# Reassigning the merge stage's gate and output products between the two weight streams, with matching changes at its boundaries with the LRU and retention stages

A Trainium2 kernel in raw Bass, reviewed for correctness before it was run.

## The reference

~~~python
import jax, jax.numpy as jnp
from jax import lax
import numpy as np
D_MODEL = 1024
BATCH = 1
SEQ = 1024
DEPTH = 1
DEC_BATCH = 1
DEC_SEQ = 32
PAST_LEN = 512
CHUNK = 64
D_LRU = 1024
N_LRU_BLOCKS = 8
LRU_BLOCK = D_LRU // N_LRU_BLOCKS
CONV_WIDTH = 4
LRU_C = 8.0
N_RET_HEADS = 8
RET_QK_DIM = 128
RET_V_DIM = 128
D_RET_QK = N_RET_HEADS * RET_QK_DIM
D_RET_V = N_RET_HEADS * RET_V_DIM
ROPE_BASE = 10000.0
N_GROUPS = 4
EXPERTS_PER_GROUP = 8
N_EXPERTS = N_GROUPS * EXPERTS_PER_GROUP
TOP_K = 2
D_EXPERT = 512
MOE_BLOCK = 128
EPS = 1e-6
IN_WIDTHS = (D_LRU, D_LRU, D_RET_QK, D_RET_QK, D_RET_V, D_RET_V, D_MODEL, D_MODEL)
D_IN = sum(IN_WIDTHS)
kernel_name = "hybrid_rglru_retention_hmoe_stream_step"
def rms_norm(x, g):
    xf = x.astype(jnp.float32)
    y = xf * lax.rsqrt(jnp.mean(xf * xf, axis=-1, keepdims=True) + EPS)
    return (y * g.astype(jnp.float32)).astype(x.dtype)
def rope(x, pos):
    half = x.shape[-1] // 2
    inv = jnp.power(ROPE_BASE, -jnp.arange(half, dtype=jnp.float32) / half)
    ang = pos.astype(jnp.float32)[:, None] * inv[None, :]
    cos = jnp.cos(ang)[None, :, None, :]
    sin = jnp.sin(ang)[None, :, None, :]
    x1, x2 = x[..., :half], x[..., half:]
    return jnp.concatenate([x1 * cos - x2 * sin, x1 * sin + x2 * cos], axis=-1)
def lru_scan(a, b, h0):
    b = b.at[:, 0].add(a[:, 0] * h0)
    def comb(l, r):
        return (l[0] * r[0], r[0] * l[1] + r[1])
    _, h = lax.associative_scan(comb, (a, b), axis=1)
    return h
def retention(q, k, v, s0, chunk):
    B, L, H, DK = q.shape
    DV = v.shape[-1]
    nc = L // chunk
    log_g = jnp.log1p(-jnp.power(2.0, -5.0 - jnp.arange(H, dtype=jnp.float32)))
    idx = jnp.arange(chunk, dtype=jnp.float32)
    intra = jnp.exp(log_g[:, None, None] * jnp.abs(idx[:, None] - idx[None, :]))
    q_dec = jnp.exp(log_g[None, :] * (idx[:, None] + 1.0))
    k_dec = jnp.exp(log_g[None, :] * (chunk - 1.0 - idx[:, None]))
    chunk_dec = jnp.exp(log_g * chunk)
    qc = q.reshape(B, nc, chunk, H, DK)
    kc = k.reshape(B, nc, chunk, H, DK)
    vc = v.reshape(B, nc, chunk, H, DV)
    scores = jnp.einsum('bnihd,bnjhd->bnhij', qc, kc) * intra[None, None]
    o_intra = jnp.einsum('bnhij,bnjhe->bnihe', scores, vc)
    kv = jnp.einsum('bnjhd,bnjhe->bnhde', kc * k_dec[None, None, :, :, None], vc)
    def step(s, kv_n):
        return chunk_dec[None, :, None, None] * s + kv_n, s
    s_final, s_in = lax.scan(step, s0, jnp.moveaxis(kv, 1, 0))
    s_in = jnp.moveaxis(s_in, 0, 1)
    o_cross = jnp.einsum('bnihd,bnhde->bnihe', qc * q_dec[None, None, :, :, None], s_in)
    return (o_intra + o_cross).reshape(B, L, H, DV), s_final
def head_group_norm(o, g):
    mu = jnp.mean(o, axis=-1, keepdims=True)
    var = jnp.mean(jnp.square(o - mu), axis=-1, keepdims=True)
    return (o - mu) * lax.rsqrt(var + EPS) * g.astype(jnp.float32).reshape(N_RET_HEADS, RET_V_DIM)
def mixer(xn, pos, conv_state, lru_h0, ret_s0, chunk, w_in, conv_w, conv_b, lru_wa, lru_ba,
          lru_wx, lru_bx, lru_lambda, ret_gn_g, w_lru_o, w_ret_o, w_out):
    B, L, _ = xn.shape
    dt = xn.dtype
    f32 = jnp.float32
    split_idx = [int(s) for s in np.cumsum(IN_WIDTHS)[:-1]]
    proj = xn @ w_in
    lx, lg, q, k, v, rg, ga, gb = jnp.split(proj, split_idx, axis=-1)
    xp = jnp.concatenate([conv_state.astype(lx.dtype), lx], axis=1)
    xc = conv_b + sum(xp[:, j:j + L] * conv_w[j] for j in range(CONV_WIDTH))
    new_conv = xp[:, -(CONV_WIDTH - 1):]
    xb = xc.reshape(B, L, N_LRU_BLOCKS, LRU_BLOCK)
    r = jax.nn.sigmoid((jnp.einsum('blnc,ncd->blnd', xb, lru_wa).reshape(B, L, D_LRU) + lru_ba).astype(f32))
    i = jax.nn.sigmoid((jnp.einsum('blnc,ncd->blnd', xb, lru_wx).reshape(B, L, D_LRU) + lru_bx).astype(f32))
    log_a = -LRU_C * r * jax.nn.softplus(-lru_lambda.astype(f32))
    a = jnp.exp(log_a)
    mult = jnp.sqrt(-jnp.expm1(2.0 * log_a))
    mult = jnp.where((pos == 0)[None, :, None], 1.0, mult)
    hs = lru_scan(a, mult * i * xc.astype(f32), lru_h0.astype(f32))
    new_h = hs[:, -1]
    y_lru = (jax.nn.gelu(lg.astype(f32)) * hs).astype(dt) @ w_lru_o
    qh = rope(q.reshape(B, L, N_RET_HEADS, RET_QK_DIM).astype(f32), pos)
    kh = rope(k.reshape(B, L, N_RET_HEADS, RET_QK_DIM).astype(f32), pos) * (RET_QK_DIM ** -0.5)
    vh = v.reshape(B, L, N_RET_HEADS, RET_V_DIM).astype(f32)
    o, new_s = retention(qh, kh, vh, ret_s0.astype(f32), chunk)
    o = head_group_norm(o, ret_gn_g).reshape(B, L, D_RET_V)
    y_ret = (jax.nn.silu(rg.astype(f32)) * o).astype(dt) @ w_ret_o
    merged = jax.nn.sigmoid(ga.astype(f32)) * y_lru.astype(f32) + jax.nn.sigmoid(gb.astype(f32)) * y_ret.astype(f32)
    out = merged.astype(dt) @ w_out
    return out, new_conv, new_h, new_s
def hier_moe(x, w_rg, b_rg, w_re, b_re, w_gate, w_up, w_down):
    T = x.shape[0]
    dt = x.dtype
    f32 = jnp.float32
    g_logits = (x @ w_rg).astype(f32) + b_rg.astype(f32)
    g_prob = jax.nn.softmax(g_logits, axis=-1)
    _, grp = lax.top_k(g_logits, 1)
    g_top = jnp.take_along_axis(g_prob, grp, axis=1)[:, 0]
    e_logits = ((x @ w_re).astype(f32) + b_re.astype(f32)).reshape(T, N_GROUPS, EXPERTS_PER_GROUP)
    sel = jnp.take_along_axis(e_logits, grp[:, :, None], axis=1)[:, 0]
    e_prob = jax.nn.softmax(sel, axis=-1)
    topv, topi = lax.top_k(e_prob, TOP_K)
    topv = topv / jnp.sum(topv, axis=-1, keepdims=True)
    gate = g_top[:, None] * topv
    eid = grp * EXPERTS_PER_GROUP + topi
    A = T * TOP_K
    flat_e = eid.reshape(A)
    flat_tok = jnp.repeat(jnp.arange(T, dtype=jnp.int32), TOP_K)
    flat_w = gate.reshape(A)
    order = jnp.argsort(flat_e, stable=True)
    se = flat_e[order]
    counts = jnp.bincount(flat_e, length=N_EXPERTS)
    padded = (counts + MOE_BLOCK - 1) // MOE_BLOCK * MOE_BLOCK
    pad_end = jnp.cumsum(padded)
    pad_start = pad_end - padded
    start = jnp.cumsum(counts) - counts
    dest = pad_start[se] + jnp.arange(A, dtype=jnp.int32) - start[se]
    nb = (A + N_EXPERTS * (MOE_BLOCK - 1) + MOE_BLOCK - 1) // MOE_BLOCK
    P = nb * MOE_BLOCK
    row_tok = jnp.zeros((P,), jnp.int32).at[dest].set(flat_tok[order])
    row_w = jnp.zeros((P,), f32).at[dest].set(flat_w[order])
    block_e = jnp.minimum(jnp.searchsorted(pad_end, jnp.arange(nb) * MOE_BLOCK, side='right'), N_EXPERTS - 1)
    xbuf = x[row_tok].reshape(nb, MOE_BLOCK, x.shape[1])
    def block_fn(args):
        xb, e = args
        h = jax.nn.silu((xb @ w_gate[e]).astype(f32)) * (xb @ w_up[e]).astype(f32)
        return h.astype(dt) @ w_down[e]
    ybuf = lax.map(block_fn, (xbuf, block_e)).reshape(P, x.shape[1])
    out = jnp.zeros((T, x.shape[1]), f32).at[row_tok].add(ybuf.astype(f32) * row_w[:, None])
    return out.astype(dt)
def run_trunk(x, pos, conv_s, lru_s, ret_s, chunk, norm_mix_g, w_in, conv_w, conv_b, lru_wa, lru_ba,
              lru_wx, lru_bx, lru_lambda, ret_gn_g, w_lru_o, w_ret_o, w_out, norm_ffn_g,
              w_router_group, b_router_group, w_router_expert, b_router_expert,
              w_exp_gate, w_exp_up, w_exp_down, norm_final_g):
    B, L, D = x.shape
    convs, lrus, rets = [], [], []
    h = x
    for l in range(DEPTH):
        mix, c_new, h_new, s_new = mixer(
            rms_norm(h, norm_mix_g[l]), pos, conv_s[l], lru_s[l], ret_s[l], chunk,
            w_in[l], conv_w[l], conv_b[l], lru_wa[l], lru_ba[l], lru_wx[l], lru_bx[l],
            lru_lambda[l], ret_gn_g[l], w_lru_o[l], w_ret_o[l], w_out[l])
        h = h + mix
        ffn = hier_moe(rms_norm(h, norm_ffn_g[l]).reshape(B * L, D), w_router_group[l], b_router_group[l],
                       w_router_expert[l], b_router_expert[l], w_exp_gate[l], w_exp_up[l], w_exp_down[l])
        h = h + ffn.reshape(B, L, D)
        convs.append(c_new)
        lrus.append(h_new)
        rets.append(s_new)
    y = rms_norm(h, norm_final_g)
    return y, jnp.stack(convs), jnp.stack(lrus), jnp.stack(rets)
def setup_inputs(seed: int = 0) -> dict:
    key = jax.random.key(seed)
    ks = jax.random.split(key, 32)
    f32 = jnp.float32
    nrm = lambda k, shape, s: jax.random.normal(k, shape, f32) * s
    u = jax.random.uniform(ks[12], (DEPTH, D_LRU), f32, 0.9 ** (1.0 / LRU_C), 0.999 ** (1.0 / LRU_C))
    return {
        'x_prompt': nrm(ks[0], (BATCH, SEQ, D_MODEL), 1.0),
        'x_sample': nrm(ks[1], (DEC_BATCH, DEC_SEQ, D_MODEL), 1.0),
        'cache_conv': nrm(ks[2], (DEPTH, DEC_BATCH, CONV_WIDTH - 1, D_LRU), 1.0),
        'state_lru': nrm(ks[3], (DEPTH, DEC_BATCH, D_LRU), 0.5),
        'state_ret': nrm(ks[4], (DEPTH, DEC_BATCH, N_RET_HEADS, RET_QK_DIM, RET_V_DIM), 0.3),
        'norm_mix_g': 1.0 + nrm(ks[5], (DEPTH, D_MODEL), 0.02),
        'w_in': nrm(ks[6], (DEPTH, D_MODEL, D_IN), D_MODEL ** -0.5),
        'conv_w': nrm(ks[7], (DEPTH, CONV_WIDTH, D_LRU), CONV_WIDTH ** -0.5),
        'conv_b': nrm(ks[8], (DEPTH, D_LRU), 0.02),
        'lru_wa': nrm(ks[9], (DEPTH, N_LRU_BLOCKS, LRU_BLOCK, LRU_BLOCK), LRU_BLOCK ** -0.5),
        'lru_ba': nrm(ks[10], (DEPTH, D_LRU), 0.02),
        'lru_wx': nrm(ks[11], (DEPTH, N_LRU_BLOCKS, LRU_BLOCK, LRU_BLOCK), LRU_BLOCK ** -0.5),
        'lru_bx': nrm(ks[13], (DEPTH, D_LRU), 0.02),
        'lru_lambda': jnp.log(u) - jnp.log1p(-u),
        'ret_gn_g': 1.0 + nrm(ks[14], (DEPTH, D_RET_V), 0.02),
        'w_lru_o': nrm(ks[15], (DEPTH, D_LRU, D_MODEL), D_LRU ** -0.5),
        'w_ret_o': nrm(ks[16], (DEPTH, D_RET_V, D_MODEL), D_RET_V ** -0.5),
        'w_out': nrm(ks[17], (DEPTH, D_MODEL, D_MODEL), D_MODEL ** -0.5),
        'norm_ffn_g': 1.0 + nrm(ks[18], (DEPTH, D_MODEL), 0.02),
        'w_router_group': nrm(ks[19], (DEPTH, D_MODEL, N_GROUPS), D_MODEL ** -0.5),
        'b_router_group': nrm(ks[20], (DEPTH, N_GROUPS), 0.01),
        'w_router_expert': nrm(ks[21], (DEPTH, D_MODEL, N_EXPERTS), D_MODEL ** -0.5),
        'b_router_expert': nrm(ks[22], (DEPTH, N_EXPERTS), 0.01),
        'w_exp_gate': nrm(ks[23], (DEPTH, N_EXPERTS, D_MODEL, D_EXPERT), D_MODEL ** -0.5),
        'w_exp_up': nrm(ks[24], (DEPTH, N_EXPERTS, D_MODEL, D_EXPERT), D_MODEL ** -0.5),
        'w_exp_down': nrm(ks[25], (DEPTH, N_EXPERTS, D_EXPERT, D_MODEL), D_EXPERT ** -0.5),
        'norm_final_g': 1.0 + nrm(ks[26], (D_MODEL,), 0.02),
    }
def reference(x_prompt, x_sample, cache_conv, state_lru, state_ret, norm_mix_g, w_in, conv_w, conv_b,
              lru_wa, lru_ba, lru_wx, lru_bx, lru_lambda, ret_gn_g, w_lru_o, w_ret_o, w_out, norm_ffn_g,
              w_router_group, b_router_group, w_router_expert, b_router_expert,
              w_exp_gate, w_exp_up, w_exp_down, norm_final_g):
    B, L, _ = x_prompt.shape
    DB, DL, _ = x_sample.shape
    pos_p = jnp.arange(L, dtype=jnp.int32)
    conv0 = jnp.zeros((DEPTH, B, CONV_WIDTH - 1, D_LRU), x_prompt.dtype)
    lru0 = jnp.zeros((DEPTH, B, D_LRU), jnp.float32)
    ret0 = jnp.zeros((DEPTH, B, N_RET_HEADS, RET_QK_DIM, RET_V_DIM), jnp.float32)
    y_prompt, conv_prompt, lru_prompt, ret_prompt = run_trunk(
        x_prompt, pos_p, conv0, lru0, ret0, CHUNK, norm_mix_g, w_in, conv_w, conv_b, lru_wa, lru_ba,
        lru_wx, lru_bx, lru_lambda, ret_gn_g, w_lru_o, w_ret_o, w_out, norm_ffn_g,
        w_router_group, b_router_group, w_router_expert, b_router_expert,
        w_exp_gate, w_exp_up, w_exp_down, norm_final_g)
    pos_s = PAST_LEN + jnp.arange(DL, dtype=jnp.int32)
    y_sample, conv_sample, lru_sample, ret_sample = run_trunk(
        x_sample, pos_s, cache_conv, state_lru, state_ret, DL, norm_mix_g, w_in, conv_w, conv_b,
        lru_wa, lru_ba, lru_wx, lru_bx, lru_lambda, ret_gn_g, w_lru_o, w_ret_o, w_out, norm_ffn_g,
        w_router_group, b_router_group, w_router_expert, b_router_expert,
        w_exp_gate, w_exp_up, w_exp_down, norm_final_g)
    return (y_prompt, y_sample, conv_prompt, lru_prompt, ret_prompt, conv_sample, lru_sample, ret_sample)
_drawn_inputs = setup_inputs
def setup_inputs(seed=0):
    import zlib
    import numpy as np
    out = dict(_drawn_inputs(seed))
    spreads = {}
    factors = {'lru_ba': 8.0,
     'lru_bx': 7.033,
     'ret_gn_g': 3.101,
     'b_router_group': 5.128,
     'b_router_expert': 4.013,
     'norm_final_g': 2.79}
    for name, (base, spread) in spreads.items():
        noise = np.random.default_rng([zlib.crc32(name.encode()), seed]).standard_normal(out[name].shape)
        drawn = base * np.exp(spread * noise) if base else spread * noise
        out[name] = __import__('jax').numpy.asarray(drawn.astype(out[name].dtype))
    for name, factor in factors.items():
        out[name] = (out[name] * factor).astype(out[name].dtype)
    return out
~~~

## The kernel before

This version passed the check below.

Parts that the change does not touch are left out, as marked.

~~~python
from contextlib import ExitStack
import numpy as np
import concourse.bass as bass
from concourse import mybir
F32 = mybir.dt.float32
F32R = mybir.dt.float32r
U32 = mybir.dt.uint32
I32 = mybir.dt.int32
ALU = mybir.AluOpType
ACT = mybir.ActivationFunctionType
AX = mybir.AxisListType
ds = bass.ds
P = 128
D = 1024
KD = D // P
SEQ = 1024
DEC = 32
PAST = 512
T = SEQ + DEC
NT = SEQ // P
NTILE = NT + 1
CT = 3
CW = T // CT
CONV = 4
PAD = CONV - 1
XP = PAD + SEQ + PAD + DEC
XC = XP - PAD
S0 = SEQ + PAD
CHUNK = 64
HEADS = 8
GROUPS = 4
PER_GROUP = 8
E = GROUPS * PER_GROUP
FE = 512
KF = FE // P
CHUNK_W = 4 * FE
SLOTS = 96
ROUT = GROUPS + E
EPS = 1e-6
BIG = 3.0e38
PR_GMIX, PR_CONVW, PR_CONVB, PR_BA, PR_BX, PR_LAM, PR_GN, PR_LRU, PR_CACHE = 0, 8, 40, 48, 56, 64, 72, 80, 88
PR_N = 112
ST_CONVP, ST_CONVS, ST_LRUP, ST_LRUS = 0, 24, 48, 56
ST_N = 64
TB_COS = 0
TB_SIN = TB_COS + T
TB_MASK = TB_SIN + T
TB_QDEC = TB_MASK + HEADS * P
TB_KDEC = TB_QDEC + HEADS * P
TB_KDECS = TB_KDEC + HEADS
TB_GT = TB_KDECS + HEADS
TB_GS = TB_GT + HEADS
TB_N = TB_GS + HEADS
CN_ID = 0
CN_TRI = CN_ID + P
CN_ONE = CN_TRI + P
CN_IOTA = CN_ONE + P
CN_TOK = CN_IOTA + P
CN_N = CN_TOK + NTILE
NOWHERE = float(1 << 20)
LOG_TERMS = 9
# ... lines 62 to 108 left out
class Mixer:
    def __init__(self, nc, ctx, R):
        self.nc, self.passed = nc, R.passed
        sb = lambda n, s, d=F32: ctx.enter_context(nc.sbuf_tensor(n, s, d))
        sem = lambda n: R.spend(ctx.enter_context(nc.semaphore(f"job_{n}")))
# ... lines 114 to 127 left out
    def bank_set(self, ctx, s):
        return [ctx.enter_context(self.nc.psum_tensor(f"job_ps{s}{c}", [P, 512], F32)) for c in range(CT)]
class Jobs:
    def __init__(self, M, before):
        self.M, self.before = M, before
    def load(self, sp, s, turn, src):
        M, turn = self.M, turn + self.before
        if not (isinstance(turn, int) and turn == 0):
            wait_alone(sp, M.split_done[s], turn, M.passed)
        sp.dma_start(M.w_raw[s][:], src.rearrange("(k p) n -> p k n", p=P)).then_inc(M.raw_in[s], 16)
    def split(self, pool, s, turn):
        M, turn = self.M, turn + self.before
        pool.wait_ge(M.raw_in[s], turn * 16 + 16)
        if not (isinstance(turn, int) and turn == 0):
            wait_alone(pool, M.tile_done[s], turn * CT, M.passed)
        pool.tensor_copy(M.w_hi[s][:], M.w_raw[s][:]).then_inc(M.hi_done[s], 1)
        pool.wait_ge(M.hi_done[s], turn + 1)
        pool.tensor_tensor(M.w_lo[s][:], M.w_raw[s][:], M.w_hi[s][:].bitcast(F32),
                           ALU.subtract).then_inc(M.split_done[s], 1)
    def column(self, pe, s, turn, c, x_hi, x_lo, before_k=lambda k: None):
        M, turn = self.M, turn + self.before
        pe.wait_ge(M.split_done[s], turn + 1)
        if not (isinstance(turn, int) and turn == 0):
            pe.wait_ge(M.tile_free[s], turn * CT + (c + 1 - CT))
        cols = slice(c * CW, (c + 1) * CW)
        out = M.psum[s][c][:, 0:CW]
# ... lines 154 to 158 left out
        mm.then_inc(M.tile_done[s], 1)
    def product(self, pe, s, turn, x_hi, x_lo, after=lambda c: None):
        for c in range(CT):
            self.column(pe, s, turn, c, x_hi, x_lo)
            after(c)
    def tile_ready(self, eng, s, turn, c):
        eng.wait_ge(self.M.tile_done[s], (turn + self.before) * CT + c + 1)
    def tile_taken(self, eng, s, turn, c):
        eng.wait_ge(self.M.tile_free[s], (turn + self.before) * CT + c + 1)
    def taken(self, eng, s, turn):
        eng.wait_ge(self.M.tile_free[s], (turn + self.before) * CT + CT)
class Programs:
    def __init__(self, sync, gpsimd, tensor, scalar, vector):
        self.sync, self.gpsimd, self.tensor, self.scalar, self.vector = sync, gpsimd, tensor, scalar, vector
def normalise(nc, A, R, J, following):
    M = J.M
    RING = 4
    with ExitStack() as ctx:
        sb = lambda n, s, d=F32: ctx.enter_context(nc.sbuf_tensor(n, s, d))
        sem = lambda n: R.spend(ctx.enter_context(nc.semaphore(n)))
# ... lines 179 to 187 left out
        pt = [[ctx.enter_context(nc.psum_tensor(f"pt{b}{n}", [P, 4, P], F32)) for n in range(2)] for b in range(2)]
        pp = ctx.enter_context(nc.psum_tensor("pp", [P, 512], F32))
# ... lines 190 to 205 left out
        with nc.Block() as block:
            @block.sync
            def _(sp):
                def load(t):
                    b = t % RING
                    if t >= RING:
# ... lines 212 to 236 left out
            def _(act):
                act.wait_ge(eps_done, 1)
                def hi(t):
                    for m in range(2):
                        act.wait_ge(turned, 2 * t + m + 1)
                        act.activation(M.xn_hi[:, 4 * m:4 * m + 4, cols(t)], pt[t % 2][m][:, :, 0:n_rows(t)],
                                       ACT.Copy).then_inc(hi_done, 1)
                for t in range(NTILE):
                    b, n = t % RING, n_rows(t)
# ... lines 246 to 324 left out
def lru(nc, keep, A, R, J, following):
    M = J.M
    with ExitStack() as ctx:
        sb = lambda n, s, d=F32: ctx.enter_context(nc.sbuf_tensor(n, s, d))
        sem = lambda n: R.spend(keep.enter_context(nc.semaphore(f"lru_{n}")))
        psum = M.psum
        pg = [ctx.enter_context(nc.psum_tensor(f"lru_pg{g}", [P, 512], F32)) for g in range(2)]
# ... lines 332 to 354 left out
        CG = XC // CT
        CONV_STEPS = 5
        CHAIN_STEPS = 8
        LAST = KD - 1
        w_in = A["w_in"][0]
    def sync(sp):
        def gates(n):
            if n:
                sp.wait_ge(gate_done, n * (2 * CT))
            for g, name in enumerate(("lru_wa", "lru_wx")):
                sp.dma_start(wg[:, g, :], A[name][0, n, :, :]).then_inc(wg_in, 16)
        def load(s, n):
            J.load(sp, s, n, w_in[:, n * P + s * D:n * P + s * D + P] if n < KD else following[s])
        gates(0)
# ... lines 369 to 378 left out
    def tensor(pe):
        def gates(n, c):
# ... lines 381 to 383 left out
            for g in range(2):
                if n or c:
                    pe.wait_ge(gate_free[g], n * CT + c)
                pe.matmul(pg[g][:, 0:CG], wg[:, g, :], xc[:, c * CG:(c + 1) * CG],
                          start=True, stop=True).then_inc(gate_done, 1)
# ... lines 389 to 395 left out
    def scalar(act):
        def conv_input(n):
# ... lines 398 to 401 left out
            for c in range(CT):
# ... lines 403 to 405 left out
                if hi - lo < CW:
                    ins = act.activation(xp[:, PAD + S0:XP], psum[0][c][:, hi - lo:CW], ACT.Copy)
                ins.then_inc(M.tile_free[0], 1)
        def gelu(n):
            if n >= 2:
                act.wait_ge(u_done, n - 1)
            for c in range(CT):
                J.tile_ready(act, 1, n, c)
                act.activation(gl[n % 2][:, c * CW:(c + 1) * CW], psum[1][c][:, 0:CW],
                               ACT.Gelu_apprx_tanh).then_inc(M.tile_free[1], 1)
        def sigmoids(n):
            for c in range(CT):
                for g, (dst, bias) in enumerate(((r, PR_BA), (ig[n % 2], PR_BX))):
                    act.wait_ge(gate_done, n * (2 * CT) + 2 * c + g + 1)
                    act.activation(dst[:, c * CG:(c + 1) * CG], pg[g][:, 0:CG], ACT.Sigmoid,
                                   bias=R.par[:, n + bias:n + bias + 1]).then_inc(gate_free[g], 1)
        def decay(n):
            act.wait_ge(gate_free[0], n * CT + CT)
            if n:
                act.wait_ge(u_done, n)
# ... lines 426 to 439 left out
    def vector(dve):
        stage = R.stage[:].rearrange("p (j n) -> p j n", n=KD)
        def conv(n):
            st = Steps(dve, conv_step, n * CONV_STEPS)
            J.taken(dve, 0, n)
            if n:
                dve.wait_ge(gate_done, n * (2 * CT))
            w = lambda j: R.par[:, n + PR_CONVW + KD * j:n + PR_CONVW + KD * j + 1]
            st.link(dve.tensor_scalar(xc[:], xp[:, 0:XC], w(0), R.par[:, n + PR_CONVB:n + PR_CONVB + 1],
# ... lines 449 to 458 left out
        def mult(n):
# ... lines 460 to 462 left out
            dve.wait_ge(xc_done, n + 1)
            dve.wait_ge(gate_free[1], n * CT + CT)
            ch.did(dve.tensor_tensor(mu[:], a[:], a[:], ALU.mult))
            ch.link(dve.tensor_tensor(x[:], x[:], xc[:], ALU.mult))
# ... lines 467 to 502 left out
    p.u_hi_free, p.u_lo_free, p.late_k, p.after_first_gate = u_hi_free, u_lo_free, range(KD), lambda act: None
    return p
def merge(nc, keep, A, R, J, tag, gate_col, w_out_name, src, dst, following, before, pe_between=lambda pe, c: None,
          entry=None):
    M = J.M
    with ExitStack() as ctx:
        sb = lambda n, s, d=F32: ctx.enter_context(nc.sbuf_tensor(f"{tag}_{n}", s, d))
        sem = lambda n: R.spend(keep.enter_context(nc.semaphore(f"{tag}_{n}")))
        psum = M.psum
        u_hi = sb("u_hi", [P, KD, T], F32R)
        u_lo = sb("u_lo", [P, KD, T], F32R)
        sg, old = M.gate, M.spare
        u_hi_done = sem("u_hi_done")
        u_split = sem("u_split")
        m_done = sem("m_done")
        m_step = sem("m_step")
        m_stored = [sem(f"m_stored{b}") for b in range(2)]
        old_in = sem("old_in")
        w_gate = A["w_in"][0][:, gate_col * D:(gate_col + 1) * D]
        w_out = A[w_out_name][0]
    def all_stored(eng):
        for b in range(2):
            eng.wait_ge(m_stored[b], 16 * KD // 2)
    def sync(sp):
        def load(s, j):
            if j < KD:
                J.load(sp, s, j, (w_gate, w_out)[s][:, j * P:(j + 1) * P])
            elif following:
                J.load(sp, s, j, following[s])
        def load_old(j):
            if src is not None:
                sp.dma_start(old[:], src[j]).then_inc(old_in, 16)
        load(0, 1)
        load(1, 1)
        load(0, 2)
        if entry:
            entry(sp)
        load_old(0)
        for j in range(KD):
            if j:
                load(0, j + 2) if j + 2 <= KD else None
                load(1, j + 1)
            if j == KD - 2 and not following:
                sp.wait_ge(u_split, KD)
                for k in range(KD):
                    sp.dma_start(R.u[:, k * D:(k + 1) * D], A["w_out"][0][k * P:(k + 1) * P, :]).then_inc(R.w_out_in, 16)
            sp.wait_ge(m_done, j * CT + CT)
            sp.dma_start(dst[j], sg[j % 2][:]).then_inc(m_stored[j % 2], 16)
            if j + 1 < KD:
                load_old(j + 1)
    def gpsimd(pool):
        J.split(pool, 0, 1)
        for j in range(1, KD):
            if j + 1 < KD or following:
                J.split(pool, 0, j + 1)
            J.split(pool, 1, j)
        if following:
            J.split(pool, 1, KD)
    def tensor(pe):
        def split_of(k):
            pe.wait_ge(u_split, k + 1)
        J.product(pe, 0, 1, M.xn_hi, M.xn_lo, lambda c: pe_between(pe, c))
        for j in range(KD):
            J.column(pe, 1, j, 0, u_hi, u_lo, before_k=split_of if j == 0 else lambda k: None)
            for c in range(1, CT):
                J.column(pe, 1, j, c, u_hi, u_lo)
            if j + 2 < KD or (following and j + 2 == KD):
                J.product(pe, 0, j + 2, M.xn_hi, M.xn_lo)
    def scalar(act):
        def sigmoid(j):
            if j >= 2:
                act.wait_ge(m_stored[j % 2], 16 * (j // 2))
            for c in range(CT):
                J.tile_ready(act, 0, j, c)
                act.activation(sg[j % 2][:, c * CW:(c + 1) * CW], psum[0][c][:, 0:CW],
                               ACT.Sigmoid).then_inc(M.tile_free[0], 1)
        sigmoid(0)
        before.after_first_gate(act)
        for k in range(KD):
            before.u_hi_free(act, k)
            act.activation(u_hi[:, k, :], M.u[:, k, :], ACT.Copy).then_inc(u_hi_done, 1)
        for j in range(1, KD):
            sigmoid(j)
    def u_lo_part(dve, ks):
        for k in ks:
            before.u_lo_free(dve, k)
            dve.wait_ge(u_hi_done, k + 1)
            dve.tensor_tensor(u_lo[:, k, :], M.u[:, k, :], u_hi[:, k, :].bitcast(F32),
                              ALU.subtract).then_inc(u_split, 1)
    def vector(dve):
        u_lo_part(dve, before.late_k)
        for j in range(KD):
            m = sg[j % 2]
            for c in range(CT):
                cols = slice(c * CW, (c + 1) * CW)
                J.tile_taken(dve, 0, j, c)
                J.tile_ready(dve, 1, j, c)
                ins = dve.tensor_tensor(m[:, cols], psum[1][c][:, 0:CW], m[:, cols], ALU.mult)
                if src is None:
                    ins.then_inc(M.tile_free[1], 1)
                    J.tile_taken(dve, 1, j, c)
                    dve.sem_inc(m_done, 1)
                    continue
                ins.then_inc(M.tile_free[1], 1)
                J.tile_taken(dve, 1, j, c)
                if c == 0:
                    dve.wait_ge(old_in, j * 16 + 16)
                dve.tensor_tensor(m[:, cols], m[:, cols], old[:, cols], ALU.add).then_inc(m_done, 1)
    p = Programs(sync, gpsimd, tensor, scalar, vector)
    p.u_lo_part, p.all_stored = u_lo_part, all_stored
    p.last_product = lambda eng: J.tile_ready(eng, 1, KD - 1, CT - 1)
    return p
class Turns:
    ORDER = (("o", 0), ("o", 1), ("o", 2), ("vt", 0), ("vt", 1), ("vt", 2), ("ot", 0), ("ot", 1), ("kt", 0),
             ("ot", 2), ("kt", 1), ("kt", 2), ("kv", 0), ("kv", 1), ("kv", 2), ("sc", 0), ("sc", 1), ("sc", 2))
    def __init__(self, nc, ctx, keep, R):
        self.passed = R.passed
        self.bank = [ctx.enter_context(nc.psum_tensor(f"ret_turn{b}", [P, 4, P], F32)) for b in range(2)]
        self.free = [R.spend(keep.enter_context(nc.semaphore(f"ret_turn_free{b}"))) for b in range(2)]
        self.done = {s: R.spend(keep.enter_context(nc.semaphore(f"ret_{s}_done"))) for s, c in self.ORDER if c == 0}
    def at(self, kind, h, stage, c):
        have = {"first": ("vt", "kt", "sc", "kv"), "loop": self.done, "last": ("o", "ot")}
        places = lambda k: [(s, x, i % 2) for i, (s, x) in enumerate(self.ORDER) if s in have[k]]
        mine = places(kind)
        n = next(i for i, (s, x, _) in enumerate(mine) if (s, x) == (stage, c))
        bank = mine[n][2]
        before = sum(b == bank for _, _, b in mine[:n])
        if kind != "first":
            before += sum(b == bank for _, _, b in places("first"))
            before = (h - 1) * sum(b == bank for _, _, b in places("loop")) + before
        return bank, before
    def claim(self, pe, kind, h, stage, c):
        b, before = self.at(kind, h, stage, c)
        if not (isinstance(before, int) and before == 0):
            wait_alone(pe, self.free[b], before, self.passed)
        return self.bank[b]
    def ready(self, eng, kind, h, head, stage, c):
        wait_alone(eng, self.done[stage], head * 3 + c + 1, self.passed)
        b, _ = self.at(kind, h, stage, c)
        return self.bank[b], self.free[b]
    def taken(self, eng, kind, h, stage):
        for c in (1, 2):
            b, before = self.at(kind, h, stage, c)
# ... lines 646 to 648 left out
def retention(nc, keep, A, R, J, out_prompt, out_sample, following, earlier):
    M = J.M
    with ExitStack() as ctx:
        sb = lambda n, s, d=F32: ctx.enter_context(nc.sbuf_tensor(f"ret_{n}", s, d))
        sem = lambda n: R.spend(keep.enter_context(nc.semaphore(f"ret_{n}")))
# ... lines 654 to 656 left out
        k_f = sb("k_features", [P, T])
        v_f = sb("v_features", [P, T])
        half = sb("rotary_half", [P, T])
        tb = sb("tables", [P, TB_N])
# ... lines 661 to 676 left out
        stats_step = sem("stats_step")
        state_step = sem("state_step")
        scored = sem("scored")
        centred = sem("centred")
        sd_out = sem("sd_out")
        on_done = sem("on_done")
        u_done = sem("u_done")
        stored = sem("state_stored")
        w_in = A["w_in"][0]
        STATE_STEPS = NT + 1
        STATS_STEPS = 2 * NTILE + 1
        ROPE_STEPS = 7
        cols = lambda t: slice(t * P, (t + 1) * P) if t < NT else slice(SEQ, T)
        rows = lambda t: P if t < NT else DEC
        one = lambda ap: ap.rearrange("p o t -> p (o t)")
    def turn_to(pe, kind, step, stage, c, src, out_free):
        bank = turns.claim(pe, kind, step, stage, c)
        for t in tiles_of(c):
            n = rows(t)
            if out_free:
                ins = pe.transpose(bank[0:n, t % 4, :], src[:, cols(t)], R.ident[:])
            else:
                ins = pe.transpose(bank[:, t % 4, 0:n], src[0:n, t, :], R.ident[0:n, 0:n])
        ins.then_inc(turns.done[stage], 1)
    def sync(sp):
        def loads(h):
            for n, col in enumerate((4, 3, 2, 5)):
                J.load(sp, n % 2, h * 2 + n // 2, w_in[:, ds(h * P + col * D, P)])
        def store(h):
            sp.wait_ge(state_step, h * STATE_STEPS + STATE_STEPS)
            sp.dma_start(out_prompt[ds(h, 1)].rearrange("o d e -> (o d) e"), state[:, NT, :]).then_inc(stored, 16)
            sp.dma_start(out_sample[ds(h, 1)].rearrange("o d e -> (o d) e"), state[:, 0, :]).then_inc(stored, 16)
        J.load(sp, 0, 1, w_in[:, 2 * D:2 * D + P])
        earlier.last_product(sp)
        sp.dma_start(tb[:], A["const_tables"]).then_inc(table_in, 16)
        sp.dma_start(s_in[:], A["state_ret"][0, 0].rearrange("h d e -> d h e")).then_inc(table_in, 16)
        J.load(sp, 1, 1, w_in[:, 5 * D:5 * D + P])
        with sp.Fori(0, HEADS - 1) as h:
            loads(h + 1)
            store(h)
        for s in range(2):
            J.load(sp, s, HEADS * 2, following[s])
        store(HEADS - 1)
    def gpsimd(pool):
        with pool.Fori(0, HEADS) as h:
            for n in range(2, 6):
                J.split(pool, n % 2, h * 2 + n // 2)
    def tensor(pe):
        def output(kind, step, head, c):
# ... lines 726 to 729 left out
            for t in tiles_of(c):
                n = rows(t)
                out = bank[0:n, t % 4, :]
                ins = pe.matmul(out, pt[0:n, t, 0:n], v_t[0:n, t, :], start=True, stop=(t == 0))
                if 0 < t < NT:
                    ins = pe.matmul(out, q_f[:, cols(t)], state[:, t, :], start=False, stop=True)
                if t == NT:
                    ins = pe.matmul(out, q_f[:, cols(t)], one(s_in[:, ds(head, 1), :]),
                                    start=False, stop=True)
            ins.then_inc(turns.done["o"], 1)
        def out_turned(kind, step, head, c):
            if c == 0:
                pe.wait_ge(on_done, head + 1)
            turn_to(pe, kind, step, "ot", c, on, False)
        def v_turned(kind, h, c):
            if c == 0:
                J.taken(pe, 0, h * 2)
            turn_to(pe, kind, h, "vt", c, v_f, True)
        def k_turned(kind, h, c):
            if c == 0:
                pe.wait_ge(k_rot, h + 1)
            turn_to(pe, kind, h, "kt", c, k_f, True)
        def score(kind, h, c):
            if c == 0:
                pe.wait_ge(q_rot, h + 1)
            bank = turns.claim(pe, kind, h, "sc", c)
            for t in tiles_of(c):
                n = rows(t)
                ins = pe.matmul(bank[0:n, t % 4, 0:n], k_f[:, cols(t)], q_f[:, cols(t)],
                                start=True, stop=True)
            ins.then_inc(turns.done["sc"], 1)
        def state_share(kind, h, c):
            if c == 0:
                turns.taken(pe, kind, h, "vt")
                turns.taken(pe, kind, h, "kt")
            bank = turns.claim(pe, kind, h, "kv", c)
            for t in tiles_of(c):
# ... lines 767 to 769 left out
        def step_of(kind, h):
            def behind_q(c):
                if kind == "loop":
                    if c == 1:
                        out_turned(kind, h, h - 1, 1)
                    else:
                        out_turned(kind, h, h - 1, c)
                if c == 1:
# ... lines 778 to 788 left out
            J.product(pe, 1, h * 2, M.xn_hi, M.xn_lo, lambda c: v_turned(kind, h, c))
            J.product(pe, 0, h * 2 + 1, M.xn_hi, M.xn_lo, behind_q)
            J.product(pe, 1, h * 2 + 1, M.xn_hi, M.xn_lo, behind_gate)
        step_of("first", 0)
        pe.wait_ge(table_in, 32)
        with pe.Fori(1, HEADS) as h:
            step_of("loop", h)
        J.product(pe, 0, HEADS * 2, M.xn_hi, M.xn_lo, lambda c: output("last", HEADS, HEADS - 1, c))
    def last_turned(pe, c):
        if c == 1:
# ... lines 799 to 805 left out
    def scalar(act):
        def take(s, turn, dst, func, after=lambda c: None):
            for c in range(CT):
                J.tile_ready(act, s, turn, c)
                act.activation(dst[:, c * CW:(c + 1) * CW], psum[s][c][:, 0:CW], func).then_inc(M.tile_free[s], 1)
                after(c)
        def step_of(kind, h):
            def take_v_t(c):
                bank, free = turns.ready(act, kind, h, h, "vt", c)
                ts = tiles_of(c)
                n = rows(ts[0])
                act.activation(v_t[0:n, ts[0]:ts[-1] + 1, :], bank[0:n, 0:len(ts), :], ACT.Copy).then_inc(free, 1)
                if kind == "loop" and c == 1:
                    deviation(act, h - 1)
            def earlier(stage, steps=3):
                if kind == "loop":
                    act.wait_ge(turns.done[stage], h * 3)
            earlier("vt")
            take(0, h * 2, v_f, ACT.Copy)
            earlier("sc")
            earlier("o")
            take(1, h * 2, k_f, ACT.Copy, take_v_t)
            take(0, h * 2 + 1, q_f, ACT.Copy)
            earlier("kv")
            if kind == "first":
                act.wait_ge(table_in, 32)
            for c in range(3):
                bank, free = turns.ready(act, kind, h, h, "kt", c)
                ts = tiles_of(c)
                n = rows(ts[0])
                dec = tb[0:n, ds(h + (TB_KDEC if c < 2 else TB_KDECS), 1)]
                act.activation(k_t[0:n, ts[0]:ts[-1] + 1, :], bank[0:n, 0:len(ts), :], ACT.Copy,
                               scale=dec).then_inc(free, 1)
            if kind == "loop":
                act.wait_ge(u_done, h * 3)
            take(1, h * 2 + 1, srg, ACT.Silu)
        earlier.last_product(act)
        earlier.all_stored(act)
        act.wait_ge(init, 1)
        step_of("first", 0)
        with act.Fori(1, HEADS) as h:
            step_of("loop", h)
    def vector(dve):
        def centre(kind, step, head):
# ... lines 850 to 870 left out
        def gated(kind, step, head):
            J.taken(dve, 1, head * 2 + 1)
            for c in range(3):
# ... lines 874 to 881 left out
                dve.sem_inc(free, 1)
        def rotate(st, x, s, turn, done):
            J.taken(dve, s, turn)
            st.did(dve.tensor_tensor(half[64:128, :], x[0:64, :], tb[0:64, TB_SIN:TB_SIN + T], ALU.mult))
# ... lines 886 to 964 left out
def out_proj(nc, A, R, H, merged, xf_rows, h_rows):
    with ExitStack() as ctx:
        sb = lambda n, s, d=F32: ctx.enter_context(nc.sbuf_tensor(f"op_{n}", s, d))
        sem = lambda n: ctx.enter_context(nc.semaphore(f"op_{n}"))
        ps = lambda n, s: ctx.enter_context(nc.psum_tensor(f"op_{n}", s, F32))
        XR = 3
# ... lines 971 to 1005 left out
        with nc.Block() as block:
# ... lines 1007 to 1056 left out
            def _(pe):
                def project(t, half):
# ... lines 1059 to 1070 left out
                    mm.then_inc(out_done[half], 1)
                def turn(t):
                    b, n = t % 2, rows(t)
                    pe.wait_ge(xf_done, t + 1)
# ... lines 1075 to 1101 left out
            def _(act):
                def split(t):
                    b, n = t % 2, rows(t)
                    act.wait_ge(m_in[b], 16 * (t // 2) + 16)
                    if t >= 2:
                        act.wait_ge(out_done[1], t - 1)
                    act.activation(m_hi[b][:, :, 0:n], m_raw[b][:, :, 0:n], ACT.Copy).then_inc(m_hi_done, 1)
                def norm(t):
                    b, n = t % 2, rows(t)
# ... lines 1111 to 1122 left out
                    for m in range(2):
                        act.wait_ge(turned, t * 2 + m + 1)
                        act.activation(xf_t[:, 4 * m:4 * m + 4, 0:n], pt[m][:, :, 0:n], ACT.Copy).then_inc(xf_t_done, 1)
                    act.wait_ge(logit_done, t + 1)
                    act.activation(H.logits[0:n, t, :], pl[0:n, :], ACT.Copy).then_inc(logit_out, 1)
                def weights(ks):
                    act.wait_ge(R.w_out_in, 16 * KD)
                    for k in ks:
                        act.activation(w_hi[:, k, :], w_raw[k], ACT.Copy).then_inc(w_hi_done, 1)
                act.wait_ge(init, 1)
                weights(range(0, 3))
# ... lines 1134 to 1139 left out
            def _(dve):
                def split(t):
                    b, n = t % 2, rows(t)
                    dve.wait_ge(m_hi_done, t + 1)
# ... lines 1144 to 1174 left out
class Router:
    def __init__(self, nc, ctx, R, H):
        sb = lambda n, s, d=F32: ctx.enter_context(nc.sbuf_tensor(f"rt_{n}", s, d))
        sem = lambda n: ctx.enter_context(nc.semaphore(f"rt_{n}"))
# ... lines 1179 to 1209 left out
        bank = ctx.enter_context(nc.psum_tensor("rt_bank", [P, 512], F32))
# ... lines 1211 to 1315 left out
        def scalar(act):
            act.wait_ge(st_turned, 1)
            act.activation(H.small[:], pst, ACT.Copy).then_inc(self.st_out, 1)
            act.wait_ge(g_in, 1)
            act.activation(g_exp[:], g_exp[:], ACT.Exp).then_inc(exp_out, 1)
            act.wait_ge(d_in, 1)
            act.activation(ratio[:], ratio[:], ACT.Exp).then_inc(exp_out, 1)
        def scalar_weights(act):
            act.wait_ge(w_turned, 1)
            act.activation(H.w_slot[:], pw, ACT.Copy).then_inc(self.weights_out, 1)
            act.wait_ge(self.weights_out, 1)
        def tensor_weights(pe):
# ... lines 1328 to 1352 left out
class Chunks:
    RAW = 8
    SPLIT = 3
    ORDER = [(e, c) for s in range(E + 1)
             for e, cs in ((s, range(4)), (s - 1, (4, 5))) if 0 <= e < E for c in cs]
    AT = {ec: n for n, ec in enumerate(ORDER)}
# ... lines 1359 to 1361 left out
def experts(nc, A, R, H, xf_rows, h_rows, outs):
    with ExitStack() as ctx:
        sb = lambda n, s, d=F32: ctx.enter_context(nc.sbuf_tensor(f"ex_{n}", s, d))
        sem = lambda n: ctx.enter_context(nc.semaphore(f"ex_{n}"))
        ps = lambda n, s: ctx.enter_context(nc.psum_tensor(f"ex_{n}", s, F32))
        SPLIT, RAW, AT, N_CHUNKS = Chunks.SPLIT, Chunks.RAW, Chunks.AT, len(Chunks.ORDER)
# ... lines 1368 to 1370 left out
        XE, ROWS = 2, 4
# ... lines 1372 to 1389 left out
        LAST = E - 1
        router = Router(nc, ctx, R, H)
        osem = lambda n: ctx.enter_context(nc.semaphore(f"ov_{n}"))
# ... lines 1393 to 1404 left out
        fsem = lambda n: ctx.enter_context(nc.semaphore(f"fi_{n}"))
# ... lines 1406 to 1414 left out
        LAST_FIRST = [NT] + list(range(NT))
# ... lines 1416 to 1431 left out
        with nc.Block() as block:
# ... lines 1433 to 1470 left out
            def _(pool):
                def load(e):
                    b = e % XE
                    if e >= XE:
# ... lines 1475 to 1625 left out
            def _(act):
                def hi(e, c):
                    n = AT[e, c]
                    act.wait_ge(H.raw_in[n % RAW], 16 * (n // RAW) + 16)
                    if n >= SPLIT:
                        act.wait_ge(used, n - SPLIT + 1)
                    act.activation(w_hi[n % SPLIT][:], H.raw[n % RAW], ACT.Copy).then_inc(hi_done, 1)
                def x_part(e):
                    for m in range(2):
                        act.wait_ge(x_turned, 2 * e + m + 1)
                        act.activation(x_hi[:, 4 * m:4 * m + 4, :], px[m][:, :, 0:SLOTS], ACT.Copy).then_inc(x_hi_done, 1)
                def h_part(e):
                    act.wait_ge(h_turned, e + 1)
                    act.activation(h_hi[:], ph[:, :, 0:SLOTS], ACT.Copy).then_inc(h_hi_done, 1)
                def silu(e):
                    act.wait_ge(used, AT[e, 1] + 1)
# ... lines 1642 to 1681 left out
                def each(i):
                    def body(t, g, n):
                        act.wait_ge(ov_gu_done, g * 2)
                        for m in range(2):
                            act.wait_ge(ov_x_turned, g * 2 + m + 1)
                            act.activation(ov_x_t[:, 4 * m:4 * m + 4, 0:n], px[m][:, :, 0:n], ACT.Copy).then_inc(ov_x_out, 1)
                        act.wait_ge(ov_gu_done, g * 2 + 1)
                        act.wait_ge(ov_hid_done, g)
                        act.activation(sil[0:n, :], pg[0:n, :], ACT.Silu).then_inc(ov_silu_done, 1)
                        act.wait_ge(ov_h_turned, g + 1)
                        act.wait_ge(ov_y_done, g * 2)
                        act.activation(ov_hid_t[:, :, 0:n], ph[:, :, 0:n], ACT.Copy).then_inc(ov_h_out, 1)
                    over_tiles(act, i, body)
                start_at_one(act, (ov_x_out, 2), (ov_silu_done, 1), (ov_h_out, 1))
# ... lines 1696 to 1777 left out
class Resident:
    def __init__(self, nc, ctx):
        sb = lambda n, s, d=F32: ctx.enter_context(nc.sbuf_tensor(n, s, d))
        self.passed = ctx.enter_context(nc.semaphore("passed"))
# ... lines 1782 to 1788 left out
        self.w_out_in = ctx.enter_context(nc.semaphore("w_out_in"))
        self.lam_neg = sb("lam_neg", [P, 8])
        self.lam_pos = sb("lam_pos", [P, 8])
    def spend(self, sem):
        self.spent.append(sem)
        return sem
class Routed:
    def __init__(self, nc, ctx, R):
        sb = lambda n, s, d=F32: ctx.enter_context(nc.sbuf_tensor(f"h_{n}", s, d))
        self.more = sb("raw_more", [P, 4 * CHUNK_W])
        self.raw = [x[:, c * CHUNK_W:(c + 1) * CHUNK_W] for x in (R.u, self.more) for c in range(4)]
        self.raw_in = [ctx.enter_context(nc.semaphore(f"raw_in{c}")) for c in range(Chunks.RAW)]
# ... lines 1801 to 1805 left out
        self.w_over = sb("w_over", [P, NTILE, E])
        self.over = sb("over", [1, E + 1], I32)
def trunk_kernel(nc, A, outs):
    y_prompt, y_sample, conv_p, lru_p, ret_p, conv_s, lru_s, ret_s = outs
    merged_lru = nc.dram_tensor("merged_lru", (KD, P, T), F32).ap()
    merged = nc.dram_tensor("merged", (KD, P, T), F32).ap()
    h_rows = nc.dram_tensor("h_rows", (T, D), F32).ap()
    xf_rows = nc.dram_tensor("xf_rows", (T, D), F32).ap()
    with ExitStack() as ctx:
        R = Resident(nc, ctx)
        with ExitStack() as mixer:
            M = Mixer(nc, mixer, R)
            block = lambda name, col=0: A[name][0][:, col * D:col * D + P]
            normalise(nc, A, R, Jobs(M, 0), (block("w_in", 0), block("w_in", 1)))
            M.psum.append(M.bank_set(mixer, 1))
            ru = lru(nc, mixer, A, R, Jobs(M, 0), (block("w_in", 6), block("w_lru_o")))
            ml = merge(nc, mixer, A, R, Jobs(M, KD), "ml", 6, "w_lru_o", None, merged_lru,
                       (block("w_in", 4), block("w_in", 3)), ru)
            rt = retention(nc, mixer, A, R, Jobs(M, 2 * KD), ret_p[0, 0], ret_s[0, 0],
                           (block("w_in", 7), block("w_ret_o")), ml)
            mr = merge(nc, mixer, A, R, Jobs(M, 2 * KD + 2 * HEADS), "mr", 7, "w_ret_o", merged_lru, merged, None, rt,
                       rt.last_turned, rt.spare_free)
            rt.next_split = mr.u_lo_part
            stages = (ru, ml, rt, mr)
            with nc.Block() as program:
                @program.sync
                def _(sp):
                    for stage in stages:
                        stage.sync(sp)
                    rt.all_stored(sp)
                    mr.all_stored(sp)
                @program.gpsimd
                def _(pool):
                    for stage in stages:
                        stage.gpsimd(pool)
# ... lines 1841 to 1852 left out
        H = Routed(nc, ctx, R)
        out_proj(nc, A, R, H, merged, xf_rows, h_rows)
        experts(nc, A, R, H, xf_rows, h_rows, (y_prompt, y_sample, conv_p, lru_p, conv_s, lru_s))
_INS = ["x_prompt", "x_sample", "cache_conv", "state_lru", "state_ret", "norm_mix_g", "w_in", "conv_w", "conv_b",
        "lru_wa", "lru_ba", "lru_wx", "lru_bx", "lru_lambda", "ret_gn_g", "w_lru_o", "w_ret_o", "w_out", "norm_ffn_g",
        "w_router_group", "b_router_group", "w_router_expert", "b_router_expert", "w_exp_gate", "w_exp_up",
        "w_exp_down", "norm_final_g"]
_OUTS = [(1, SEQ, D), (1, DEC, D), (1, 1, PAD, D), (1, 1, D), (1, 1, HEADS, P, P),
         (1, 1, PAD, D), (1, 1, D), (1, 1, HEADS, P, P)]
def kernel(**inputs):
# ... lines 1863 to 1871 left out
    for name, a in [(n, inputs[n]) for n in _INS] + [("w_chunks", chunks), ("const_tables", tables), ("const_small", small)]:
        a = _np.ascontiguousarray(a)
        arrays[f"in_{name}"] = a
        A[name] = nc.dram_tensor(f"in_{name}", a.shape, mybir.dt.from_np(a.dtype), kind="ExternalInput").ap()
    outs = [nc.dram_tensor(f"out_{i}", shape, F32, kind="ExternalOutput").ap() for i, shape in enumerate(_OUTS)]
# ... lines 1877 to 1880 left out
~~~

## The change

The mixer feeds its projections through two weight streams, each with its own raw, high and low buffers and three PSUM banks. The merge stage ran two consecutive gate products on stream 0 at its start, so the second had to wait for its weights to be split. The change keeps gate 0 on stream 0, moves the later gates to stream 1 and puts the output products on stream 0, so that consecutive products alternate streams. The prefetched blocks and retention's first value product take the slots that this numbering gives them, and the final output product of the last merge stays on stream 1.

~~~diff
--- before.py
+++ after.py
@@ -522,27 +522,30 @@
         w_out = A[w_out_name][0]
     def all_stored(eng):
         for b in range(2):
             eng.wait_ge(m_stored[b], 16 * KD // 2)
+    gate_at = lambda j: (1, j - 1) if j else (0, 0)
+    out_at = lambda j: (0, j + 1) if j < KD - 1 or following else (1, KD - 1)
     def sync(sp):
-        def load(s, j):
+        def load_gate(j):
             if j < KD:
-                J.load(sp, s, j, (w_gate, w_out)[s][:, j * P:(j + 1) * P])
+                J.load(sp, *gate_at(j), w_gate[:, j * P:(j + 1) * P])
             elif following:
-                J.load(sp, s, j, following[s])
+                J.load(sp, 1, j - 1, following[j - KD])
+        def load_out(j):
+            J.load(sp, *out_at(j), w_out[:, j * P:(j + 1) * P])
         def load_old(j):
             if src is not None:
                 sp.dma_start(old[:], src[j]).then_inc(old_in, 16)
-        load(0, 1)
-        load(1, 1)
-        load(0, 2)
+        load_out(0)
+        load_gate(2)
+        load_out(1)
         if entry:
             entry(sp)
         load_old(0)
         for j in range(KD):
-            if j:
-                load(0, j + 2) if j + 2 <= KD else None
-                load(1, j + 1)
+            load_gate(j + 3) if j + 3 <= KD + 1 else None
+            load_out(j + 2) if j + 2 < KD else None
             if j == KD - 2 and not following:
                 sp.wait_ge(u_split, KD)
                 for k in range(KD):
                     sp.dma_start(R.u[:, k * D:(k + 1) * D], A["w_out"][0][k * P:(k + 1) * P, :]).then_inc(R.w_out_in, 16)
@@ -550,33 +553,35 @@
             sp.dma_start(dst[j], sg[j % 2][:]).then_inc(m_stored[j % 2], 16)
             if j + 1 < KD:
                 load_old(j + 1)
     def gpsimd(pool):
-        J.split(pool, 0, 1)
-        for j in range(1, KD):
-            if j + 1 < KD or following:
-                J.split(pool, 0, j + 1)
-            J.split(pool, 1, j)
-        if following:
-            J.split(pool, 1, KD)
+        for j in range(KD):
+            J.split(pool, *out_at(j))
+            if j + 2 < KD:
+                J.split(pool, *gate_at(j + 2))
+            elif following:
+                J.split(pool, 1, j + 1)
     def tensor(pe):
         def split_of(k):
             pe.wait_ge(u_split, k + 1)
-        J.product(pe, 0, 1, M.xn_hi, M.xn_lo, lambda c: pe_between(pe, c))
+        J.product(pe, *gate_at(1), M.xn_hi, M.xn_lo, lambda c: pe_between(pe, c))
         for j in range(KD):
-            J.column(pe, 1, j, 0, u_hi, u_lo, before_k=split_of if j == 0 else lambda k: None)
+            J.column(pe, *out_at(j), 0, u_hi, u_lo, before_k=split_of if j == 0 else lambda k: None)
             for c in range(1, CT):
-                J.column(pe, 1, j, c, u_hi, u_lo)
-            if j + 2 < KD or (following and j + 2 == KD):
-                J.product(pe, 0, j + 2, M.xn_hi, M.xn_lo)
+                J.column(pe, *out_at(j), c, u_hi, u_lo)
+            if j + 2 < KD:
+                J.product(pe, *gate_at(j + 2), M.xn_hi, M.xn_lo)
+            elif following and j + 2 == KD:
+                J.product(pe, 1, KD - 1, M.xn_hi, M.xn_lo)
     def scalar(act):
         def sigmoid(j):
             if j >= 2:
                 act.wait_ge(m_stored[j % 2], 16 * (j // 2))
+            s, turn = gate_at(j)
             for c in range(CT):
-                J.tile_ready(act, 0, j, c)
-                act.activation(sg[j % 2][:, c * CW:(c + 1) * CW], psum[0][c][:, 0:CW],
-                               ACT.Sigmoid).then_inc(M.tile_free[0], 1)
+                J.tile_ready(act, s, turn, c)
+                act.activation(sg[j % 2][:, c * CW:(c + 1) * CW], psum[s][c][:, 0:CW],
+                               ACT.Sigmoid).then_inc(M.tile_free[s], 1)
         sigmoid(0)
         before.after_first_gate(act)
         for k in range(KD):
             before.u_hi_free(act, k)
@@ -592,26 +597,24 @@
     def vector(dve):
         u_lo_part(dve, before.late_k)
         for j in range(KD):
             m = sg[j % 2]
+            s, turn = out_at(j)
             for c in range(CT):
                 cols = slice(c * CW, (c + 1) * CW)
-                J.tile_taken(dve, 0, j, c)
-                J.tile_ready(dve, 1, j, c)
-                ins = dve.tensor_tensor(m[:, cols], psum[1][c][:, 0:CW], m[:, cols], ALU.mult)
+                J.tile_taken(dve, *gate_at(j), c if gate_at(j)[0] != s else CT - 1)
+                J.tile_ready(dve, s, turn, c)
+                dve.tensor_tensor(m[:, cols], psum[s][c][:, 0:CW], m[:, cols], ALU.mult).then_inc(M.tile_free[s], 1)
+                J.tile_taken(dve, s, turn, c)
                 if src is None:
-                    ins.then_inc(M.tile_free[1], 1)
-                    J.tile_taken(dve, 1, j, c)
                     dve.sem_inc(m_done, 1)
                     continue
-                ins.then_inc(M.tile_free[1], 1)
-                J.tile_taken(dve, 1, j, c)
                 if c == 0:
                     dve.wait_ge(old_in, j * 16 + 16)
                 dve.tensor_tensor(m[:, cols], m[:, cols], old[:, cols], ALU.add).then_inc(m_done, 1)
     p = Programs(sync, gpsimd, tensor, scalar, vector)
     p.u_lo_part, p.all_stored = u_lo_part, all_stored
-    p.last_product = lambda eng: J.tile_ready(eng, 1, KD - 1, CT - 1)
+    p.last_product = lambda eng: J.tile_ready(eng, *out_at(KD - 1), CT - 1)
     return p
 class Turns:
     ORDER = (("o", 0), ("o", 1), ("o", 2), ("vt", 0), ("vt", 1), ("vt", 2), ("ot", 0), ("ot", 1), ("kt", 0),
              ("ot", 2), ("kt", 1), ("kt", 2), ("kv", 0), ("kv", 1), ("kv", 2), ("sc", 0), ("sc", 1), ("sc", 2))
@@ -688,8 +691,10 @@
         ROPE_STEPS = 7
         cols = lambda t: slice(t * P, (t + 1) * P) if t < NT else slice(SEQ, T)
         rows = lambda t: P if t < NT else DEC
         one = lambda ap: ap.rearrange("p o t -> p (o t)")
+    def v_at(kind, h):
+        return (0, h * 2) if kind == "loop" else (1, -1)
     def turn_to(pe, kind, step, stage, c, src, out_free):
         bank = turns.claim(pe, kind, step, stage, c)
         for t in tiles_of(c):
             n = rows(t)
@@ -742,9 +747,9 @@
                 pe.wait_ge(on_done, head + 1)
             turn_to(pe, kind, step, "ot", c, on, False)
         def v_turned(kind, h, c):
             if c == 0:
-                J.taken(pe, 0, h * 2)
+                J.taken(pe, *v_at(kind, h))
             turn_to(pe, kind, h, "vt", c, v_f, True)
         def k_turned(kind, h, c):
             if c == 0:
                 pe.wait_ge(k_rot, h + 1)
@@ -820,9 +825,9 @@
             def earlier(stage, steps=3):
                 if kind == "loop":
                     act.wait_ge(turns.done[stage], h * 3)
             earlier("vt")
-            take(0, h * 2, v_f, ACT.Copy)
+            take(*v_at(kind, h), v_f, ACT.Copy)
             earlier("sc")
             earlier("o")
             take(1, h * 2, k_f, ACT.Copy, take_v_t)
             take(0, h * 2 + 1, q_f, ACT.Copy)
@@ -1817,13 +1822,13 @@
             M = Mixer(nc, mixer, R)
             block = lambda name, col=0: A[name][0][:, col * D:col * D + P]
             normalise(nc, A, R, Jobs(M, 0), (block("w_in", 0), block("w_in", 1)))
             M.psum.append(M.bank_set(mixer, 1))
-            ru = lru(nc, mixer, A, R, Jobs(M, 0), (block("w_in", 6), block("w_lru_o")))
+            ru = lru(nc, mixer, A, R, Jobs(M, 0), (block("w_in", 6), A["w_in"][0][:, 6 * D + P:6 * D + 2 * P]))
             ml = merge(nc, mixer, A, R, Jobs(M, KD), "ml", 6, "w_lru_o", None, merged_lru,
                        (block("w_in", 4), block("w_in", 3)), ru)
             rt = retention(nc, mixer, A, R, Jobs(M, 2 * KD), ret_p[0, 0], ret_s[0, 0],
-                           (block("w_in", 7), block("w_ret_o")), ml)
+                           (block("w_in", 7), A["w_in"][0][:, 7 * D + P:7 * D + 2 * P]), ml)
             mr = merge(nc, mixer, A, R, Jobs(M, 2 * KD + 2 * HEADS), "mr", 7, "w_ret_o", merged_lru, merged, None, rt,
                        rt.last_turned, rt.spare_free)
             rt.next_split = mr.u_lo_part
             stages = (ru, ml, rt, mr)
~~~

## The check

The check is the build for the chip, then a run in the instruction-level simulator with its race detector on. The run must end, and the outputs must be finite and agree with the reference within bounds. The ways it can end:

A. it passes
B. a data race: two accesses to the same memory (SBUF, PSUM or DRAM) that nothing orders, a PSUM bank conflict among them
C. a semaphore race: a wait that different increments can meet, or an increment or clear that is not ordered with a wait and can change what the wait sees
D. deadlock or hang: instructions wait on each other for ever, whether the build finds the cycle, the simulator stops, or the run times out
E. NaN or inf turns up in an output or on the way
F. wrong values: finite, but they differ from the reference by more than the check allows
G. a read of memory that was never written or still holds another tile's data, or an access out of bounds
H. the build refuses the kernel: no space, an operand or instruction that the hardware rules do not allow, or a check of the builder such as low-precision accumulation
I. the chip stops the program with an error

## The review, before the run

**Slot numbering.** In `ml` (`before` = 8, `following` set), stream 0 holds gate 0 at turn 0 and out 0..7 at turns 1..8. Stream 1 holds gates 1..7 at turns 0..6, v at 7 and k at 8. Retention has `before` = 16, so its (1,-1) is v and its (1,0) is k. `v_at` returns these for the first head, and both `take` and `v_turned` use it. Retention's q at (0,1) follows out 7 directly. In `mr`, stream 0 ends at out 6 (turn 7) and stream 1 at out 7 (turn 7). No slot is doubled or skipped.

**Sources.** Stream 1 turn 0 is now gate 1. Both callers pass `6 * D + P` and `7 * D + P`, which match `gate_col` 6 and 7. `following[j - KD]` gives v, then k. Safe.

**Loads against splits.** `load_out(0)`, `load_out(1)` and the loop's `load_out(2..7)` cover all outs. `load_gate(2)` and the loop's 3..9 cover the gates and both following blocks. The pool splits (0,1), (1,1), (0,2), (1,2) and so on. It ends with (0,8), (1,8) in `ml` and (0,7), (1,7) in `mr`. Every split has one load and one product, except k, whose product belongs to retention.

**Deadlock.** At trip j, SP now waits inside `load_out(j + 2)` for the split of out j+1, hence for product out j, before it stores j.
- Out j needs DVE to have taken out j-1. That needs sigmoid j-1, whose store wait reaches back to trip j-3, and `old` j-1, loaded at the end of trip j-2.
- The pool's preceding split of gate j+2 needs gate j+1, which precedes out j on PE. Gate j+1 needs sigmoid j, hence store j-2.
- All of these come earlier in SP's program. At j = 0, out 0 waits on the split of its weights, on gate 0's freed columns and on `u_split`, which need nothing later from SP.
- At the `ml` end, v needs sigmoid 7 (store 5), and the split of k needs v. Both close.

**`tile_free`, now incremented by two engines on one stream.** This place deserves the least trust.
- Out 0 follows gate 0 on stream 0. PE may start out 0 column 0 after one gate column is freed, so an early DVE increment could be mistaken for ACT's second. The expression `c if gate_at(j)[0] != s else CT - 1` makes DVE wait for all three gate increments before its first one.
- In `mr`, gate 7 (1,6) and out 7 (1,7) share stream 1. The same expression waits for relative count 21, and DVE then makes 22..24.
- DVE's out 7 on stream 0 is followed by ACT's q. ACT first passes `earlier.all_stored(act)`. That covers store 7, which follows `m_done`, which DVE raises after its own `tile_taken`.
- Stream 1 in `ml` and into retention is freed by ACT only. `J.taken(pe, 1, -1)` waits for 15·3+3 = 48, exactly v's third column.

**PSUM banks.** Each column waits for the previous turn's same column to be taken. The consumers index `psum[s][c]` with the new s. Safe.

**Reused SBUF.** Retention's tables and features may reuse storage of `u_hi` and `u_lo`. `last_product` now names `out_at(KD - 1)`, which is (0,8) in `ml` and still the stage's last PE product. ACT and SP both wait on it.

**`sg` and `old`.** `sg[j % 2]` is rewritten only after `m_stored` for j-2. `old` is reloaded after `m_done`. Both are unchanged.

**Numerics and build.** The products have the same operands and split. There are no new tensors or semaphores, and the starred arguments match the signatures.

**Residue.** Retention's `u_hi_free`, `spare_free` and the end of its vector program are not shown. A hard-coded reference there to the old gate 1 slot (0,17) would break, but stages otherwise name their own turns.

Chances: A 88%, B 2%, C 3%, D 4%, E 0.5%, F 1.5%, G 0.5%, H 0.4%, I 0.1%.

Forecast: A

## The result

The version passed the check.

## An earlier try

An earlier version of this change failed with a semaphore race:

~~~text
SemaphoreRace: DVE (I-7314) increments semaphore 111:job_tile_free1 from 117 to 118 and is not ordered after PE (I-5765)'s wait for it >= 116, which can be met by Activation (I-6361) (incremented it to 116) and also by this update: on hardware the wait may pass after either.
~~~

From that version to this one:

~~~diff
--- before.py
+++ after.py
@@ -595,19 +595,19 @@
             dve.tensor_tensor(u_lo[:, k, :], M.u[:, k, :], u_hi[:, k, :].bitcast(F32),
                               ALU.subtract).then_inc(u_split, 1)
     def vector(dve):
         u_lo_part(dve, before.late_k)
         for j in range(KD):
             m = sg[j % 2]
             s, turn = out_at(j)
             for c in range(CT):
                 cols = slice(c * CW, (c + 1) * CW)
-                J.tile_taken(dve, *gate_at(j), c)
+                J.tile_taken(dve, *gate_at(j), c if gate_at(j)[0] != s else CT - 1)
                 J.tile_ready(dve, s, turn, c)
                 dve.tensor_tensor(m[:, cols], psum[s][c][:, 0:CW], m[:, cols], ALU.mult).then_inc(M.tile_free[s], 1)
                 J.tile_taken(dve, s, turn, c)
                 if src is None:
                     dve.sem_inc(m_done, 1)
                     continue
                 if c == 0:
                     dve.wait_ge(old_in, j * 16 + 16)
                 dve.tensor_tensor(m[:, cols], m[:, cols], old[:, cols], ALU.add).then_inc(m_done, 1)
~~~

## Which parts matter

Each of these was run through the same check:

- the change without its part at lines 564 to 578 (from `J.product(pe, 0, 1, M.xn_hi, M.xn_lo, lambda c: pe_between(pe, c))`) of the kernel before: failed with a data race ("PsumBankConflict: PSUM bank conflict (core 0): Activation READ(job_ps00) and the earlier DVE READ(job_ps00) both use PSUM bank 0, partitions 0-31, and nothing orders them: the earlier instruction is DVE instruction #213 and engine Activation is only synchronized with DVE instructions through #204. Two engines may not access one 2048-byte PSUM bank within the same 32-partition quadrant at the same time, reads included and whether or not their bytes overlap (here partitions 0-127 on DVE and 0-127 on Activation): the bank is one single-ported RAM per partit")
- the change without its part at lines 596 to 613 (from `for c in range(CT):`) of the kernel before: failed with a data race ("PsumBankConflict: PSUM bank conflict (core 0): DVE READ(job_ps10) and the earlier Activation READ(job_ps10) both use PSUM bank 3, partitions 0-31, and nothing orders them: the earlier instruction is Activation instruction #185 and engine DVE is only synchronized with Activation instructions through #184. Two engines may not access one 2048-byte PSUM bank within the same 32-partition quadrant at the same time, reads included and whether or not their bytes overlap (here partitions 0-127 on Activation and 0-127 on DVE): the bank is one single-ported RAM per")

## Why

**Shared `tile_free` semaphore.** This is the riskiest place, and an earlier try failed there. In `mr`, `before` is 32. Gate 7 sits at (1,6), which is turn 38, so ACT's three increments of `job_tile_free1` bring it to 115, 116 and 117. Out 7 sits at (1,7), turn 39, and DVE makes 118, 119 and 120. PE's columns of out 7 wait through `pe.wait_ge(M.tile_free[s], turn * CT + (c + 1 - CT))`, so for 115, 116 and 117.

With `J.tile_taken(dve, *gate_at(j), c)`, DVE's first increment needed only count 115 and PE's column 0. It could itself have made 116 while ACT had not yet read the second gate column. PE's column 1 could then have overwritten that bank. The report names this wait: "PE (I-5765)'s wait for it >= 116".

The version that passes uses `c if gate_at(j)[0] != s else CT - 1`. DVE now waits for 117, which only ACT can bring about, before it adds anything. No wait for 115 to 117 can be met by a DVE increment.

**Gate 0 and out 0 on stream 0.** These also share a stream, but other lines order them already. PE's out 0 column 0 waits `pe.wait_ge(u_split, k + 1)`. Each `u_split` follows `u_hi_done`, which ACT raises only after `sigmoid(0)` in its program. All three gate increments therefore come before DVE's first. This fits the report naming only stream 1, though one report does not prove it.

**Who reads which bank.** PE, ACT and DVE must all follow `gate_at` and `out_at`.
- With the old vector part, DVE waits on (1,0) for out 0, while ACT's `sigmoid(1)` waits on (1,0) for gate 1. Both are released by the same product and nothing orders the two reads. That run failed with a bank conflict on `job_ps10`.
- The part at lines 564 to 578 holds the tensor lines and also the slots in ACT's `sigmoid`. With it left out, PE writes gate 1 at (0,1) and ACT's `sigmoid(1)` reads it there, while DVE expects out 0 at (0,1). Again one product releases both reads and nothing orders them. That run failed with a conflict on `job_ps00`. The trip in which the two reads met is not settled.

**Boundary into retention.** In `ml`, stream 1 carries gates 1 to 7 at relative turns 0 to 6, v at 7 and k at 8. Retention reads v as `(1, -1)`, and `J.taken` waits for (−1 + 16)·3 + 3 = 48. On stream 0, DVE's out 7 makes 49 to 51 and ACT's q then makes 52 to 54. ACT cannot start early, because `earlier.all_stored(act)` needs the last store. That store needs `m_done`, which follows DVE's own `J.tile_taken(dve, s, turn, c)`. A gate block left as `block("w_ret_o")` in `following` would have put the wrong weights in gate 1 (not run).

**SP, pool and PE order.** At trip j, while out j+2 is on stream 0, `load_out(j + 2)` makes SP wait for the split of out j+1, and so for product out j, before SP stores j. In `mr`, trip 5's `load_out(7)` goes to stream 1 and waits for the split of gate 7 instead. Out j needs gate j+1, which needs sigmoid j, which needs store j−2. That store stands earlier in SP's program, so this chain closes no cycle.

**Not settled.** Runs with a part left out are shown for two parts: the tensor lines together with `sigmoid`, and the vector lines together with `last_product`. Neither was separated further. The sync, pool, retention and `following` parts rest on reading, and on the pass of the whole.

## On a chip

No run on a chip is shown. The PSUM skill page says the hardware does not arbitrate two engines in one bank and quadrant but reports an error and can return wrong data, so there the ordering rests on the program's semaphores and each engine's own order. Real engine timing and float32r numerics are left open, and nothing shown covers them.

## The review in hindsight

The forecast was right. The deciding step was the section on `tile_free` "now incremented by two engines on one stream". It named this as the place of least trust and closed it with `c if gate_at(j)[0] != s else CT - 1`, relative count 21 for `mr`. That is absolute 117, and the earlier try failed with a wait for 116 just below it.

One flaw is real. The hazard was illustrated with out 0: "PE may start out 0 column 0 after one gate column is freed, so an early DVE increment could be mistaken for ACT's second." There `pe.wait_ge(u_split, k + 1)` already holds PE until ACT has finished `sigmoid(0)` and made `u_hi`. The place that truly depended on the expression was gate 7 and out 7 of `mr`, which the review mentioned second and did not work out in absolute counts.

## What to carry to other kernels

When work is renumbered between shared slots, list for each counting semaphore which engine makes each value. Wherever a second engine takes over, check that its first increment is ordered after the first engine's last one; a wait for the matching column alone failed here, at out 7 of `mr`. Producer and every consumer must change numbering together: leaving PE and ACT on the old slots, or DVE on them, gave two unordered readers of one PSUM bank.
